# A change to a kernel

A Trainium2 kernel in raw Bass. Each change is traced through the code before it is run; then its result is given, and at the end why.

## The inputs

From the reference program:

~~~python
D_MODEL = 1024
BATCH = 1
SEQ = 256
DEPTH = 2
DEC_BATCH = 8
DEC_SEQ = 8
PAST_LEN = 2048
PAGE_SIZE = 128
N_MIXERS = 2
N_LAYERS_A = (DEPTH + 1) // 2
N_LAYERS_B = DEPTH // 2
A_HEADS = 8
A_KEY = 128
A_VAL = D_MODEL // A_HEADS
B_HEADS = 4
B_KEY = D_MODEL // 2 // B_HEADS
B_VAL = D_MODEL // B_HEADS
B_GATE_RANK = 16
B_GATE_NORMALIZER = 16.0
CHUNK = 16
MEM_LEN = 256
X_HEADS = 4
X_HEAD_DIM = D_MODEL // X_HEADS
N_EXPERTS = 16
N_GROUPS = 4
EXPERTS_PER_GROUP = N_EXPERTS // N_GROUPS
TOP_K = 2
D_EXPERT = 512
DN_ALPHA = (2 * DEPTH) ** 0.25
DN_BETA = (8 * DEPTH) ** -0.25
LN_EPS = 1e-5
RMS_EPS = 1e-6
A_IN = 2 * A_HEADS * A_KEY + A_HEADS * A_VAL + D_MODEL
B_IN = 2 * B_HEADS * B_KEY + B_HEADS * B_VAL + D_MODEL + B_GATE_RANK
kernel_name = "hgrn2_gla_memxattn_grouped_moe_step"
F32 = jnp.float32
_drawn_inputs = setup_inputs
def setup_inputs(seed: int = 0) -> dict:
    key = jax.random.key(seed)
    ks = iter(jax.random.split(key, 32))
    def nrm(shape, scale):
        return jax.random.normal(next(ks), shape, F32) * scale
    D = D_MODEL
    return {
        "x_prompt": nrm((BATCH, SEQ, D), 1.0),
        "x_sample": nrm((DEC_BATCH, DEC_SEQ, D), 1.0),
        "state_hgrn": nrm((N_LAYERS_A, DEC_BATCH, A_HEADS, A_KEY, A_VAL), 0.5),
        "state_gla": nrm((N_LAYERS_B, DEC_BATCH, B_HEADS, B_KEY, B_VAL), 1.0),
        "cache_mem_k": nrm((DEPTH, DEC_BATCH, MEM_LEN, X_HEADS, X_HEAD_DIM), 1.0),
        "cache_mem_v": nrm((DEPTH, DEC_BATCH, MEM_LEN, X_HEADS, X_HEAD_DIM), 1.0),
        "mem_prompt": nrm((BATCH, MEM_LEN, D), 1.0),
        "hgrn_w_in": nrm((N_LAYERS_A, D, A_IN), D ** -0.5),
        "hgrn_lb_logits": nrm((DEPTH + 1, A_HEADS * A_KEY), 0.1),
        "hgrn_norm_g": 1.0 + nrm((N_LAYERS_A, A_VAL), 0.02),
        "hgrn_w_out": nrm((N_LAYERS_A, A_HEADS * A_VAL, D), DN_BETA * (A_HEADS * A_VAL) ** -0.5),
        "gla_w_in": nrm((N_LAYERS_B, D, B_IN), D ** -0.5),
        "gla_w_gk2": nrm((N_LAYERS_B, B_GATE_RANK, B_HEADS * B_KEY), B_GATE_RANK ** -0.5),
        "gla_b_gk2": nrm((N_LAYERS_B, B_HEADS * B_KEY), 0.02),
        "gla_norm_g": 1.0 + nrm((N_LAYERS_B, B_VAL), 0.02),
        "gla_w_out": nrm((N_LAYERS_B, B_HEADS * B_VAL, D), DN_BETA * (B_HEADS * B_VAL) ** -0.5),
        "xattn_w_q": nrm((DEPTH, D, D), D ** -0.5),
        "xattn_w_kv": nrm((DEPTH, D, 2 * D), D ** -0.5),
        "xattn_w_o": nrm((DEPTH, D, D), DN_BETA * D ** -0.5),
        "router_w": nrm((D, N_EXPERTS), D ** -0.5),
        "router_bias": nrm((N_EXPERTS,), 0.01),
        "moe_w_gate": nrm((DEPTH, N_EXPERTS, D, D_EXPERT), D ** -0.5),
        "moe_w_up": nrm((DEPTH, N_EXPERTS, D, D_EXPERT), D ** -0.5),
        "moe_w_down": nrm((DEPTH, N_EXPERTS, D_EXPERT, D), DN_BETA * D_EXPERT ** -0.5),
        "ln_g": 1.0 + nrm((DEPTH, 3, D), 0.02),
        "ln_b": nrm((DEPTH, 3, D), 0.02),
    }
def setup_inputs(seed=0):
    import zlib
    import numpy as np
    out = dict(_drawn_inputs(seed))
    spreads = {}
    factors = {'hgrn_norm_g': 3.232, 'gla_b_gk2': 6.455, 'gla_norm_g': 8.0}
    for name, (base, spread) in spreads.items():
        noise = np.random.default_rng([zlib.crc32(name.encode()), seed]).standard_normal(out[name].shape)
        drawn = base * np.exp(spread * noise) if base else spread * noise
        out[name] = __import__('jax').numpy.asarray(drawn.astype(out[name].dtype))
    for name, factor in factors.items():
        out[name] = (out[name] * factor).astype(out[name].dtype)
    return out
~~~

## The kernel

This version passes the check below. Parts that the changes do not touch are left out, as marked.

~~~python
from contextlib import ExitStack
import concourse.bass as bass
from concourse import mybir
F32 = mybir.dt.float32
F32R = mybir.dt.float32r
I32 = mybir.dt.int32
U32 = mybir.dt.uint32
ACT = mybir.ActivationFunctionType
ALU = mybir.AluOpType
AX_X = mybir.AxisListType.X
P = 128
D = 1024
KT = D // P
# ... lines 14 to 17 left out
TILES = 3
# ... lines 19 to 22 left out
EXPERTS, GROUPS, EPG = 16, 4, 4
# ... lines 24 to 29 left out
NB = 512
# ... lines 31 to 43 left out
MR, MH = 8, 4
# ... lines 45 to 101 left out
def side_order(first, last):
    out = [(1 if first else -1, "cw", 0)]
    for j, (what, n) in sorted(SIDE.items()):
        if (what == "s" and first) or (what in "gt" and last):
            continue
        out.append((j, what, n))
# ... lines 108 to 115 stand in the diff
    return static if groups is None else groups * per + static
def decoder_step(nc, a):
    with ExitStack() as ctx:
        def sb(name, shape, dt=F32):
            return ctx.enter_context(nc.sbuf_tensor(name, shape, dt))
        def sem(name):
            return ctx.enter_context(nc.semaphore(name))
        with nc.sbuf_tensor("raw", [P, NR, 4, NB], F32) as raw:
            pass
        w_lo = sb("w_lo", [P, NR, 4, NB], F32R)
        with nc.sbuf_tensor("hi_raw", [P, NH, 4, NB], F32) as hi_raw:
            pass
        w_hi = sb("w_hi", [P, NH, 4, NB], F32R)
        x = sb("x", [P, TILES, D])
        xt_hi = sb("xt_hi", [P, KT, TILES * P], F32R)
        xt_lo = sb("xt_lo", [P, KT, TILES * P], F32R)
        ln_gb = sb("ln_gb", [P, 2, D])
        ident = sb("ident", [P, P])
# ... lines 134 to 136 left out
        before = sb("before", [P, P])
# ... lines 138 to 154 left out
        r_hi = sb("r_hi", [P, KT, EXPERTS], F32R)
        r_lo = sb("r_lo", [P, KT, EXPERTS], F32R)
# ... lines 157 to 160 left out
        mean_var = sb("mean_var", [P, TILES, 2])
        rstd = sb("rstd", [P, TILES])
# ... lines 163 to 165 left out
        ps = ctx.enter_context(nc.psum_tensor("ps", [P, 8, 512], F32))
# ... lines 167 to 173 left out
        for l in range(LAYERS):
            H, V, VB, _ = mixer_shape(l)
# ... lines 176 to 205 left out
        st_moe = stage("moe", {
# ... lines 207 to 209 left out
            "y_hi": ([P, D], F32R), "y_lo": ([P, D], F32R),
# ... lines 211 to 213 left out
            "sc": ([P, TILES, EXPERTS], F32), "sel": ([P, TILES, EXPERTS], F32),
            "pair": ([P, TILES, GROUPS, 6], F32), "gs": ([P, TILES, GROUPS], F32),
            "gm": ([P, TILES], F32), "g": ([P, TILES, GROUPS], F32),
            "r1": ([P, TILES, EXPERTS], F32), "r2": ([P, TILES, EXPERTS], F32), "r3": ([P, TILES, EXPERTS], F32),
            "m1": ([P, TILES], F32), "pos": ([P, TILES, GROUPS], F32), "p2": ([P, TILES, GROUPS], F32),
            "mc": ([P, 1], F32), "mc2": ([P, 1], F32)})
        loaded = [sem(f"w_loaded{i}") for i in range(MR)]
        w_high = sem("w_high")
        w_low = sem("w_low")
        w_used = sem("w_used")
        evac = [sem("evac0"), sem("evac1")]
        xt_ps, xt_h, xt_l, xt_pad = sem("xt_ps"), sem("xt_h"), sem("xt_l"), sem("xt_pad")
        v_high = sem("v_high")
        consts_in, consts = sem("consts_in"), sem("consts")
        ident_made = sem("ident_made")
# ... lines 229 to 235 stand in the diff
        mx_sig, mx_fg, mx_ln, mx_scan = sem("mx_sig"), sem("mx_fg"), sem("mx_ln"), sem("mx_scan")
        mx_lr, mx_lrc, mx_z, mx_min = sem("mx_lr"), sem("mx_lrc"), sem("mx_z"), sem("mx_min")
        hd_t, hd_e, hd_tab, hd_kp, hd_qp = sem("hd_t"), sem("hd_e"), sem("hd_tab"), sem("hd_kp"), sem("hd_qp")
        hd_lev, hd_carry, hd_sc, hd_tr = sem("hd_lev"), sem("hd_carry"), sem("hd_sc"), sem("hd_tr")
        hd_sel, hd_kt, hd_u, hd_mid, hd_end = sem("hd_sel"), sem("hd_kt"), sem("hd_u"), sem("hd_mid"), sem("hd_end")
        hd_kh, hd_kl, hd_km, hd_vh, hd_vl = sem("hd_kh"), sem("hd_kl"), sem("hd_km"), sem("hd_vh"), sem("hd_vl")
        hd_in, hd_os, hd_sa = sem("hd_in"), sem("hd_os"), sem("hd_sa")
        hd_o, hd_us, hd_ss = sem("hd_o"), sem("hd_us"), sem("hd_ss")
        hd_sq, hd_og, hd_ms, hd_ln, hd_r = sem("hd_sq"), sem("hd_og"), sem("hd_ms"), sem("hd_ln"), sem("hd_r")
        hd_y, hd_hi, hd_fin = sem("hd_y"), sem("hd_hi"), sem("hd_fin")
        s0_in = [sem("s0_in0"), sem("s0_in1"), sem("s0_in2")]
        s0_out = [sem("s0_out0"), sem("s0_out1"), sem("s0_out2")]
        s_out = [sem("s_out0"), sem("s_out1")]
        at_z = sem("at_z")
        at_v = [sem(f"at_v{i}") for i in range(7)]
        at_tr, at_ka, at_kv = sem("at_tr"), sem("at_ka"), sem("at_kv")
        at_sc, at_max, at_exp, at_p = sem("at_sc"), sem("at_max"), sem("at_exp"), sem("at_p")
        at_vs, at_pt, at_pta, at_ptv, at_pv = sem("at_vs"), sem("at_pt"), sem("at_pta"), sem("at_ptv"), sem("at_pv")
        at_ona, at_onv, at_ot, at_oh, at_ol = sem("at_ona"), sem("at_onv"), sem("at_ot"), sem("at_oh"), sem("at_ol")
        rt_w, rt_c, rt_ps, rt_e, rt_g, rt_pos, rt_n, rt_comb = sem("rt_w"), sem("rt_c"), sem("rt_ps"), sem("rt_e"), sem("rt_g"), sem("rt_pos"), sem("rt_n"), sem("rt_comb")
        mo = [{k: sem(f"mo{l}_{k}") for k in (
# ... lines 257 to 295 left out
        def _(sp):
            def load(k, groups, src, dst=None):
# ... lines 298 to 305 left out
                sp.dma_start(raw[:, slot_of(k)] if dst is None else dst, src).then_inc(loaded[slot_of(k)], 16)
# ... lines 307 to 314 left out
            def dense(first, last, groups):
                for k in range(first, last):
                    l = 0 if k < CHUNKS0 else 1
                    n = k - keys_no(l)
                    if 0 <= n < KV_CHUNKS:
                        kind, n = ("k", n) if n < BATCHES else ("v", n - BATCHES + NH)
                        load(k, groups, memory(l, kind, n), raw[:, slot_of(k)].rearrange("p (t u) c -> p t u c", u=2))
                        if (kind, n) == ("k", 3):
                            values(l, 0)
                        elif (kind, n) == ("k", BATCHES - 1):
                            values(l, 1)
                            values(l, 2)
                        elif (kind, n) == ("v", 4):
                            sp.wait_ge(at_sc, 3 * l + 2)
                            values(l, 5)
                    else:
                        k2 = k - l * KV_CHUNKS - (KV_CHUNKS if n >= KV_CHUNKS else 0)
                        w, col = block_source(k2 // 2)
                        load(k, groups, chunk_of(w, col, k2 % 2))
                        if n == KV_CHUNKS + 1:
                            sp.wait_ge(at_sc, 3 * l + 3)
                            for n in range(6, BATCHES):
                                values(l, n)
# ... lines 338 to 363 left out
            for l in range(LAYERS):
                H, V, VB, _ = mixer_shape(l)
# ... lines 366 to 411 left out
        def _(pool):
            steps = [0]
            def link(ins):
                steps[0] += 1
                ins.then_inc(pool_step, 1)
                pool.wait_ge(pool_step, steps[0])
# ... lines 418 to 472 left out
            def load_ln(q):
                if q:
                    pool.wait_ge(ln_done, TILES * q)
                pool.dma_start(ln_gb[:, 0, :], a["ln_g"][q // 3, q % 3].partition_broadcast(P)).then_inc(ln_in, 16)
                pool.dma_start(ln_gb[:, 1, :], a["ln_b"][q // 3, q % 3].partition_broadcast(P)).then_inc(ln_in, 16)
# ... lines 478 to 548 left out
            for l in range(LAYERS):
                H, V, VB, _ = mixer_shape(l)
# ... lines 551 to 577 left out
        def _(act):
            splits = [0]
            def split(k, groups):
# ... lines 581 to 591 left out
                nc.scalar.activation(hi_at(hi_slot(k)), raw_at(r), ACT.Copy).then_inc(w_high, 1)
            def split_expert(l, j, g, first):
# ... lines 594 to 596 left out
                nc.scalar.activation(hi_at(j % MH), raw_at(j % MR), ACT.Copy).then_inc(w_high, 1)
            def split_next(n, g):
# ... lines 599 to 601 left out
                nc.scalar.activation(hi_at(hi_slot(k)), raw_at(slot_of(k)), ACT.Copy).then_inc(w_high, 1)
# ... lines 603 to 608 left out
                act.wait_ge(w_used, at(chunk_no(db) + 2, groups, GCH))
                return nc.scalar.activation(out, ins, func, **kw)
            def transposed(u, tiles):
                for kt in range(KT):
# ... lines 613 to 622 stand in the diff
                act.wait_ge(mo[l]["read"], added)
                rows, aside = x[0:n, t, :], st_moe["h"][0:n].rearrange("p e f -> p (e f)")
                nc.scalar.activation(aside, rows, ACT.Copy, scale=-1.0 / D, accum_out=mean_var[0:n, t, 0:1]).then_inc(ln_mean, 1)
                act.wait_ge(ln_mean, TILES * l + t + 1)
                nc.scalar.activation(aside, rows, ACT.Square, bias=mean_var[0:n, t, 0:1], accum_out=mean_var[0:n, t, 1:2]).then_inc(ln_var, 1)
                act.wait_ge(ln_var, TILES * q + t + 1)
                rs = rstd[0:n, t:t + 1]
                nc.scalar.activation(rs, mean_var[0:n, t, 1:2], ACT.Ln, bias=ln_eps[0:n, 0:1], scale=1.0 / D).then_inc(act_step, 1)
                act.wait_ge(act_step, TILES * q + t + 1)
                nc.scalar.activation(rs, rs, ACT.Exp, scale=-0.5).then_inc(ln_rstd, 1)
            def turned(u, t):
                n = live(t)
                per = NB // n
                for half in range(KT // per):
                    act.wait_ge(xt_ps, turns(u, t) + half + 1)
                    nc.scalar.activation(xt_hi[:, per * half:per * (half + 1), t * P:t * P + n],
# ... lines 639 to 659 stand in the diff
                act.wait_ge(hd_t, c + 1 if l == 0 else 3)
                hs = slice(4 * c, 4 * c + 4)
                e, b = m["e"], m["b"][:, hs, :]
                nc.scalar.activation(e[:, 1, hs, :], e[:, 0, hs, :], ACT.Exp, scale=-gs)
# ... lines 664 to 668 left out
            def head_keys(l, h):
                m, n = st_mix[l], l * 8 + h
                act.wait_ge(hd_tr, n + 1)
                nc.scalar.activation(m["kt"][:, n % 2], ps[:, 2, 0:PROMPT], ACT.Copy).then_inc(hd_kt, 1)
                if h:
                    act.wait_ge(hd_km, n)
                nc.scalar.activation(high_low_keys(l)[0:96], ps[0:96, 2, PROMPT:2 * PROMPT].rearrange("p (f k) -> p f k", f=2), ACT.Copy).then_inc(hd_kh, 1)
            def head_rows(l, h):
                V, m, n = mixer_shape(l)[1], st_mix[l], l * 8 + h
                act.wait_ge(hd_in, n + 1)
                nc.scalar.activation(m["os"][:, 0], ps[:, 5, 0:2 * V], ACT.Copy).then_inc(hd_os, 1)
            def head_mid(l, h):
# ... lines 681 to 684 left out
                nc.scalar.activation(m["st"][:, n % 2, 0:V], ps[:, 3, 0:V], ACT.Copy).then_inc(hd_mid, 1)
# ... lines 686 to 693 left out
            def head_norm(l, h):
# ... lines 695 to 703 left out
                nc.scalar.activation(xt_hi[:, h * VB:(h + 1) * VB, 0:NT], m["y"][:], ACT.Copy).then_inc(hd_hi, 1)
# ... lines 705 to 707 left out
            for db in range(KV_BLOCKS):
# ... lines 709 to 711 left out
                block_out(db, None, st_kv["out"][:, par], ps[:, 4 * par:4 * par + 2, :], ACT.Copy).then_inc(evac[par], 1)
# ... lines 713 to 715 left out
            nc.scalar.activation(r_hi[:], router[:], ACT.Copy).then_inc(rt_w, 1)
# ... lines 717 to 719 left out
            for l in range(LAYERS):
# ... lines 721 to 725 left out
                def decay_args():
                    act.wait_ge(mx_lr, 1)
                    nc.scalar.activation(m["lr_t"], ps[0:16, 7, 0:NT], ACT.Copy).then_inc(mx_lrc, 1)
# ... lines 729 to 736 left out
                for nb in range(IN_BLOCKS[l]):
# ... lines 738 to 747 left out
                    elif kind == "v":
# ... lines 749 to 755 left out
                        nc.scalar.activation(m["v"][64:P, 2, c * NB:(c + 1) * NB], ps[0:64, 4 * par + 2, :], ACT.Copy).then_inc(v_high, 1)
# ... lines 757 to 787 left out
                for c in range(2):
# ... lines 789 to 791 left out
                    nc.scalar.activation(t_["qs"][:, 4 * c:4 * c + 4, :, 0:8], ps[:, b4:b4 + 4, PROMPT:NT].rearrange("p c (b i) -> p c b i", b=8),
                                         ACT.Copy).then_inc(evac[d2 % 2], 1)
                def keys_out(n):
                    for s in (0, 2):
# ... lines 796 to 798 left out
                        nc.scalar.activation(t_["kt"][:, n % KT_SLOTS, 2 * s:2 * s + 2, :], ps[:, key_bank(n, s), :].rearrange("p (b m) -> p b m", b=2),
                                             ACT.Copy).then_inc(at_ka, 1)
# ... lines 801 to 808 left out
                def prompt_pt(r):
                    act.wait_ge(at_pt, 8 * l + r + 1)
                    nc.scalar.activation(t_["pt"][:, r % 2, :, (r // 2) * P:(r // 2 + 1) * P],
                                         ps[:, (0, 1, 6, 7)[r], :].rearrange("p (h q) -> p h q", h=XH), ACT.Copy).then_inc(at_pta, 1)
                def samples_pt(r):
                    act.wait_ge(at_pt, 8 * l + 4 + 2 * r + 1)
                    nc.scalar.activation(t_["pts"][:, r, 0], ps[:, 6 - 2 * r, :].rearrange("p (h s) -> p h s", h=XH), ACT.Copy).then_inc(at_pta, 1)
                def rows_out(r):
# ... lines 817 to 820 left out
                    nc.scalar.activation(t_["rows"][:, r, 0:NB], ps[:, 6 - 2 * r, :], ACT.Copy).then_inc(at_ona, 1)
                def rows_back(r):
                    act.wait_ge(at_ot, 2 * l + r + 1)
                    nc.scalar.activation(xt_hi[:, :, PROMPT + 32 * r:PROMPT + 32 * r + 32].rearrange("p k (b i) -> p k b i", b=4),
                                         ps[:, 2 - 2 * r:4 - 2 * r, :].rearrange("p a (k b i) -> p (a k) b i", k=4, b=4)[:, :, :, 0:8],
                                         ACT.Copy).then_inc(at_oh, 1)
# ... lines 827 to 840 left out
                for c in range(2):
                    act.wait_ge(at_pv, 2 * l + c + 1)
                    nc.scalar.activation(xt_hi[:, 4 * c:4 * c + 4, 0:PROMPT], ps[:, 2 - 2 * c:4 - 2 * c, :].rearrange("p a (b q) -> p (a b) q", b=2),
                                         ACT.Copy).then_inc(at_oh, 1)
# ... lines 845 to 856 left out
                layer_norm(3 * l + 1, 3 + 3 * l, True)
                m, s = st_moe, mo[l]
                g0 = 0 if groups is None else groups
                for j in range(2):
                    split_expert(l, j, g0, True)
                act.wait_ge(rt_ps, 2 * l + 1)
                nc.scalar.activation(m["rt"][:], ps[0:EXPERTS, 4, 0:TILES * P], ACT.Copy).then_inc(rt_c, 1)
                act.wait_ge(rt_ps, 2 * l + 2)
                nc.scalar.activation(m["sc"][:].rearrange("p t e -> p (t e)"), ps[:, 5, 0:TILES * EXPERTS], ACT.Exp, scale=-1.0).then_inc(rt_e, 1)
                for j in range(2, MH):
                    split_expert(l, j, g0, True)
                def side(i, what, n, k, bank_no=7):
                    if what == "s":
# ... lines 870 to 872 left out
                    if what == "cw":
                        nc.scalar.activation(m["cw"][:], bank[:, 0:EPG], ACT.Copy).then_inc(s["read"], 1)
                    elif what == "pt":
                        nc.scalar.activation(m["pick_t"][:], bank[:, 0:TILES * P], ACT.Copy).then_inc(s["read"], 1)
                    elif what == "g":
                        nc.scalar.activation(m["xg"][:, n * NB:(n + 1) * NB], bank, ACT.Copy).then_inc(s["read"], 1)
                    else:
                        nc.scalar.activation(xt_hi[:, 4 * n:4 * n + 4, 0:P], bank.rearrange("p (k s) -> p k s", k=4), ACT.Copy).then_inc(s["xgh"], 1)
                def sums_out(g):
                    act.wait_ge(w_used, at(base, g, GCH))
                    nc.scalar.activation(m["y_hi"][:].rearrange("p (a c) -> p a c", a=2), ps[:, 4:6, :], ACT.Copy).then_inc(s["yh"], 1)
                def visit(i, first, last_one):
                    g = i if groups is None else groups + i
# ... lines 886 to 888 left out
                    for j in range(GCH):
# ... lines 890 to 894 left out
                        if j in T_AFTER:
                            e = T_AFTER[j]
                            act.wait_ge(s["t"], i * EPG + e + 1)
                            nc.scalar.activation(m["ht_hi"][:, e % 2], ps[:, 6, :].rearrange("p (k s) -> p k s", k=4), ACT.Copy).then_inc(s["hth"], 1)
# ... lines 899 to 901 left out
                        if first and 4 <= j < 4 + TILES:
                            act.wait_ge(s["xl"], TILES)
                            nc.scalar.activation(x[:, j - 4, :], x[:, j - 4, :], ACT.Copy, scale=ALPHA).then_inc(s["scaled"], 1)
# ... lines 905 to 931 left out
        def _(dve):
            splits, steps = [0], [0]
            def link(ins):
                steps[0] += 1
                ins.then_inc(dve_step, 1)
                dve.wait_ge(dve_step, steps[0])
            def split(k, groups):
                dve.wait_ge(w_high, at(k + 1, groups, GCH))
                nc.vector.tensor_tensor(lo_at(slot_of(k)), raw_at(slot_of(k)), hi_at(hi_slot(k)).bitcast(F32), ALU.subtract).then_inc(w_low, 1)
            def split_expert(k, j, g):
                dve.wait_ge(w_high, at(k + 1, g, GCH))
                nc.vector.tensor_tensor(lo_at(j % MR), raw_at(j % MR), hi_at(j % MH).bitcast(F32), ALU.subtract).then_inc(w_low, 1)
            def split_next(n, g):
                k = CHUNKS0 + n
                dve.wait_ge(w_high, at(k + GCH + 1, g, GCH))
                nc.vector.tensor_tensor(lo_at(slot_of(k)), raw_at(slot_of(k)), hi_at(hi_slot(k)).bitcast(F32), ALU.subtract).then_inc(w_low, 1)
# ... lines 948 to 954 left out
            def transposed(u, tiles):
                for kt in range(KT):
                    dve.wait_ge(xt_h, 8 * u + kt + 1)
                    nc.vector.tensor_tensor(xt_lo[:, kt, 0:tiles * P], ps[:, kt % 4, 0:tiles * P],
                                            xt_hi[:, kt, 0:tiles * P].bitcast(F32), ALU.subtract).then_inc(xt_l, 1)
# ... lines 960 to 968 left out
            def samples_pad(src):
                nc.vector.tensor_copy(xt_hi[:, :, NT:TILES * P], src).then_inc(xt_pad, 1)
            def tile_stats(t, c):
                n = live(t)
                return nc.vector.bn_stats(stats[0:n, t, 6 * c:6 * c + 6], x[0:n, t, c * NB:(c + 1) * NB])
# ... lines 974 to 983 left out
                link(ins)
            def tile_norm(q, t):
                n = live(t)
# ... lines 987 to 998 stand in the diff
                dve.wait_ge(ln_mean, TILES * l + t + 1)
                if t:
                    dve.wait_ge(ln_done, TILES * q + t)
                aside = st_moe["xg"][0:n, :]
                link(nc.vector.scalar_tensor_tensor(out=aside, in0=x[0:n, t, :], scalar=mean_var[0:n, t, 0:1], in1=ln_gb[0:n, 0, :],
                                                    op0=ALU.add, op1=ALU.mult))
# ... lines 1005 to 1037 stand in the diff
            nc.vector.memset(x[64:P, 2, :], 0.0).then_inc(x_pad, 1)
            transposed(0, 2)
            split_ahead(-1, None)
            for db in range(KV_BLOCKS):
                split_ahead(db, None)
                if db == 1:
# ... lines 1044 to 1049 left out
                    nc.vector.tensor_tensor(lb_rows[:], lb_rows[:], lb_tmp[:].unsqueeze(1).to_broadcast([P, 3, 8]), ALU.subtract).then_inc(consts, 1)
            transposed(1, TILES)
            dve.wait_ge(xt_l, 16)
            samples_pad(xt_lo[:, :, PROMPT:NT].bitcast(F32))
            dve.wait_ge(consts, 5)
            link(nc.vector.tensor_tensor(lb_tmp[:], lb_rows[:, 0, :], lb_rows[:, 1, :], ALU.add))
            link(nc.vector.tensor_tensor(lb_tmp[:], lb_tmp[:], lb_rows[:, 2, :], ALU.add))
# ... lines 1057 to 1061 left out
            nc.vector.tensor_tensor(r_lo[:], router[:], r_hi[:].bitcast(F32), ALU.subtract).then_inc(rt_w, 1)
            groups = None
            for l in range(LAYERS):
# ... lines 1065 to 1069 left out
                def scan(hh):
                    nc.vector.tensor_tensor_scan(m["b"][:, hh, :], carry[:], m["b"][:, hh, :], 0.0, ALU.mult, ALU.add).then_inc(mx_scan, 1)
                def gate_args(c):
                    hs = slice(4 * c, 4 * c + 4)
                    dve.wait_ge(mx_scan, 8 * l + 4 * c + 4)
                    for off, size, mid in ((0, CH, CH // 2), (PROMPT, 8, 4)):
                        end = PROMPT if off == 0 else NT
                        b, lo, hi = (x[:, hs, off:end].rearrange("p h (c i) -> p h c i", i=size) for x in (m["b"], m["e"][:, 0], m["e"][:, 3]))
# ... lines 1078 to 1102 left out
                for nb in range(IN_BLOCKS[l]):
# ... lines 1104 to 1125 left out
                    if kind == "f":
# ... lines 1127 to 1132 left out
                        nc.vector.tensor_scalar(m["k"][:, hs, :], m["b"][:, hs, :], -1.0, 1.0, ALU.mult, ALU.add).then_inc(mx_fg, 1)
                    if kind == "v":
                        dve.wait_ge(v_high, 2 * l + c + 1)
                        cols = m["v"][64:P, 2, c * NB:(c + 1) * NB]
                        nc.vector.tensor_tensor(cols, cols, ps[64:P, 4 * par + 2, :], ALU.add).then_inc(evac[par], 1)
# ... lines 1138 to 1184 left out
                def values_low():
# ... lines 1186 to 1188 left out
                    nc.vector.tensor_tensor(out[32:64, 1, :], v[96:P, 2, :], out[96:P, 0, :].bitcast(F32), ALU.subtract).then_inc(hd_vl, 1)
                def head_end(h):
# ... lines 1191 to 1195 left out
                    nc.vector.scalar_tensor_tensor(out=st[:, V:2 * V], in0=st[:, 0:V], scalar=m["d128"][:, h, 1:2],
                                                   in1=ps[:, 3, V:2 * V], op0=ALU.mult, op1=ALU.add).then_inc(hd_end, 1)
# ... lines 1198 to 1204 left out
                def head_out(h):
# ... lines 1206 to 1212 left out
                    nc.vector.tensor_tensor(xt_hi[:, rows, NT:TILES * P], m["y"][:, :, PROMPT:NT], xt_hi[:, rows, PROMPT:NT].bitcast(F32), ALU.subtract).then_inc(hd_fin, 1)
                def head_states(h, turns_of):
                    n = 8 * l + h
                    for f in turns_of:
                        dve.wait_ge(hd_us, us_done(l, h) + f + 1)
                        per = NB // V
# ... lines 1219 to 1256 left out
                        nc.vector.tensor_copy(t_["kt"][:, n % KT_SLOTS, 2 * s:2 * s + 2, :],
                                              ps[:, key_bank(n, s), :].rearrange("p (b m) -> p b m", b=2)).then_inc(at_kv, 1)
                def row_max(t, banks, scored):
# ... lines 1260 to 1262 left out
                    nc.vector.tensor_scalar(t_["mx"][:, t, :], t_["rs"][:, t, :], -float(D // XH) ** -0.5, None, ALU.mult).then_inc(at_max, 1)
# ... lines 1264 to 1275 left out
                def rows_out(r):
# ... lines 1277 to 1280 left out
                    nc.vector.tensor_copy(t_["rows"][:, r, NB:D], ps[:, 7 - 2 * r, :]).then_inc(at_onv, 1)
                def rows_back(r):
# ... lines 1283 to 1287 left out
                    nc.vector.tensor_tensor(xt_hi[:, :, NT + 32 * r:NT + 32 * r + 32].rearrange("p k (b i) -> p k b i", b=4), bank, high, ALU.subtract).then_inc(at_ol, 1)
# ... lines 1289 to 1308 left out
                for c in range(2):
                    dve.wait_ge(at_oh, 4 * l + c + 1)
                    nc.vector.tensor_tensor(xt_lo[:, 4 * c:4 * c + 4, 0:PROMPT], ps[:, 2 - 2 * c:4 - 2 * c, :].rearrange("p a (b q) -> p (a b) q", b=2),
                                            xt_hi[:, 4 * c:4 * c + 4, 0:PROMPT].bitcast(F32), ALU.subtract).then_inc(at_ol, 1)
# ... lines 1313 to 1318 left out
                split(splits[0], groups)
                splits[0] += 1
                rows_out(1)
                rows_back(1)
# ... lines 1323 to 1330 stand in the diff
                split_expert(base, 0, g0)
                dve.wait_ge(rt_e, l + 1)
                inverse(m["sc"][:])
                V_ = nc.vector
                link(V_.tensor_tensor(m["sel"][:], m["sc"][:], r_bias[:].unsqueeze(1).to_broadcast([P, TILES, EXPERTS]), ALU.add))
                sel = m["sel"][:].rearrange("p t (g e) -> p t g e", g=GROUPS)
                V_.tensor_tensor(m["pair"][:, :, :, 0:3], sel[:, :, :, 0:3], sel[:, :, :, 1:4], ALU.add)
                V_.tensor_tensor(m["pair"][:, :, :, 3:5], sel[:, :, :, 0:2], sel[:, :, :, 2:4], ALU.add)
                link(V_.tensor_tensor(m["pair"][:, :, :, 5:6], sel[:, :, :, 0:1], sel[:, :, :, 3:4], ALU.add))
# ... lines 1340 to 1379 left out
                def side(i, what, n, k, bank_no=7):
                    bank = ps[:, bank_no, :]
                    if what == "s":
# ... lines 1383 to 1385 left out
                        V_.tensor_tensor(cols, cols, bank[0:rows], ALU.add).then_inc(s["read"], 1)
                    elif what == "pt":
# ... lines 1388 to 1394 left out
                        V_.tensor_scalar(u_slot[:], u_slot[:], -float(P), None, ALU.add).then_inc(s["step"], 1)
                    elif what == "t":
                        dve.wait_ge(s["xgh"], 2 * i + n + 3)
                        V_.tensor_tensor(xt_lo[:, 4 * n:4 * n + 4, 0:P], bank.rearrange("p (k s) -> p k s", k=4),
                                         xt_hi[:, 4 * n:4 * n + 4, 0:P].bitcast(F32), ALU.subtract).then_inc(s["read"], 1)
                def sums_out(i):
                    dve.wait_ge(s["yh"], i)
                    V_.tensor_tensor(m["y_lo"][:].rearrange("p (a c) -> p a c", a=2), ps[:, 4:6, :],
                                     m["y_hi"][:].rearrange("p (a c) -> p a c", a=2).bitcast(F32), ALU.subtract).then_inc(s["yl"], 1)
                def visit(i, first, last_one):
# ... lines 1405 to 1408 left out
                    for j in range(GCH):
# ... lines 1410 to 1414 left out
                        if j in T_AFTER:
                            e = T_AFTER[j]
                            dve.wait_ge(s["hth"], i * EPG + e + 1)
                            V_.tensor_tensor(m["ht_lo"][:, e % 2], ps[:, 6, :].rearrange("p (k s) -> p k s", k=4),
                                             m["ht_hi"][:, e % 2].bitcast(F32), ALU.subtract).then_inc(s["htl"], 1)
# ... lines 1420 to 1460 left out
                if l == 0:
                    turned(4, 1)
                    turned(4, 2)
                    dve.wait_ge(xt_l, turns(4, 2) + 1)
# ... lines 1465 to 1467 left out
        def _(pe):
            mm = nc.tensor.matmul
            def three(out, hi_w, lo_w, hi_x, lo_x, start, stop, x_moves, shared=False):
                for n, (w, v) in enumerate(((hi_w, hi_x), (hi_w, lo_x), (lo_w, hi_x)) if x_moves else
                                           ((hi_w, hi_x), (lo_w, hi_x), (hi_w, lo_x))):
                    lhs, rhs = (w, v) if x_moves else (v, w)
                    ins = mm(out, lhs, rhs, start=start and n == 0, stop=stop and n == 2, skip_group_check=shared)
                return ins
            def tile_products(par, r, rh, kc, kt, t):
                start, stop = kt == 0, kt == KT - 1
                if t == 2:
                    if kt:
                        mm(ps[0:64, 4 * par + 2, :], xt_hi[:, kt, PROMPT:NT], w_lo[:, r, kc, :], start=False, stop=False)
                    ins = mm(ps[:, 4 * par + 2, :], xt_hi[:, kt, PROMPT:TILES * P], w_hi[:, rh, kc, :], start=start, stop=stop)
                    if kt == 0:
                        ins = mm(ps[0:64, 4 * par + 2, :], xt_hi[:, kt, PROMPT:NT], w_lo[:, r, kc, :], start=False, stop=False)
# ... lines 1484 to 1490 stand in the diff
                for half in range(2):
                    k = chunk_no(db) + half
                    pe.wait_ge(w_low, at(k + 1, groups, GCH))
# ... lines 1494 to 1499 stand in the diff
                                cols = slice(n * P, (n + 1) * P)
                                ins = three(ps[:, 4 * par + n, 0:NT], w_hi[:, rh, kc, cols], w_lo[:, r, kc, cols],
                                            xt_hi[:, kt, 0:NT], xt_lo[:, kt, 0:NT], start, stop, True)
                        else:
                            for t in range(tiles):
                                ins = tile_products(par, r, rh, kc, kt, t)
                    ins.then_inc(w_used, 1)
# ... lines 1507 to 1515 left out
            def second_half(db, groups, heads):
# ... lines 1517 to 1520 left out
                    pe.wait_ge(hd_fin, heads[0] + kt // heads[1] + 1)
                    for t in range(TILES):
                        ins = tile_products(db % 2, slot_of(k), hi_slot(k), kc, kt, t)
# ... lines 1524 to 1540 stand in the diff
            def keep_busy(count, bank):
                pe.wait_ge(rt_w, 1)
                rows = r_hi[:].rearrange("p k e -> p (k e)")
# ... lines 1544 to 1570 stand in the diff
                        pe.wait_ge(xt_l, 8 * u + kt - 3)
                    for t in range(tiles):
                        ins = nc.tensor.transpose(ps[:, kt % 4, t * P:(t + 1) * P], src[:, t, kt * P:(kt + 1) * P], ident[:])
                    ins.then_inc(xt_ps, 1)
                pe.wait_ge(xt_l, 8 * u + 8)
# ... lines 1576 to 1627 left out
            def head_output(l, h):
                H, V, VB, _ = mixer_shape(l)
# ... lines 1630 to 1652 left out
            def head_samples(l, h, turns_of):
                V, VB, m, n = mixer_shape(l)[1], mixer_shape(l)[2], st_mix[l], l * 8 + h
                per = NB // V
# ... lines 1656 to 1669 left out
            def head_mean(l, h):
                H, V, VB, _ = mixer_shape(l)
# ... lines 1672 to 1691 left out
            for l in range(LAYERS):
                H, V, VB, _ = mixer_shape(l)
# ... lines 1694 to 1729 left out
                for h in range(H):
# ... lines 1731 to 1743 left out
                    if h == 0:
                        keep_busy(9 if l == 0 else 5, 4)
                    head_samples(l, h, (0, 1))
                half_tile(last, groups, 0, 1, (8 * l, VB))
                if l == 1:
                    head_samples(l, H - 1, (2, 3))
                half_tile(last, groups, 0, 2, (8 * l, VB))
                head_mean(l, H - 1)
# ... lines 1752 to 1758 stand in the diff
                t_ = st_att
                def keys_in(n):
                    k = keys_no(l) + n
                    pe.wait_ge(loaded[slot_of(k)], at(16 * loads_of(k), groups, 16 * GCH // MR))
                    rows = raw[:, slot_of(k)].rearrange("p (t u) c -> p t (u c)", u=2)
                    for s in range(4):
                        if n == KT_SLOTS and s >= 2:
                            pe.wait_ge(at_exp, 4 * l + 2)
                        elif n:
                            pe.wait_ge(at_ka if s % 2 == 0 else at_kv, key_copies(l, n - 1, s))
                        for b2 in range(2):
                            for mh in range(2):
                                ins = nc.tensor.transpose(ps[:, key_bank(n, s), b2 * MEM + mh * P:b2 * MEM + (mh + 1) * P],
                                                          rows[:, mh, (2 * s + b2) * P:(2 * s + b2 + 1) * P], ident[:])
# ... lines 1773 to 1856 left out
                sample_values(1)
                samples_rows(1)
                pe.wait_ge(at_ol, 4 * (l + 1))
                dense(db + 4, groups, "N")
# ... lines 1861 to 1866 stand in the diff
                m, s = st_moe, mo[l]
                pe.wait_ge(rt_c, l + 1)
                for t in range(TILES):
                    ins = nc.tensor.transpose(ps[:, 5, t * EXPERTS:(t + 1) * EXPERTS], m["rt"][:, t * P:(t + 1) * P], ident[0:EXPERTS, 0:EXPERTS])
                ins.then_inc(rt_ps, 1)
                m, s = st_moe, mo[l]
                keep_busy(12, 6)
# ... lines 1874 to 1880 left out
                keep_busy(15, 6)
# ... lines 1882 to 1910 left out
                def visit(i, first, last_one):
# ... lines 1912 to 1915 left out
                    for j, (what, e, half) in enumerate(MOE_ORDER):
                        hi, lo = hi_at(j % MH), lo_at(j % MR)
# ... lines 1918 to 1950 left out
                for k, (what, n, bank) in enumerate((("g", 0, 7), ("g", 1, 6), ("t", 0, 2), ("t", 1, 3))):
# ... lines 1952 to 1958 left out
                keep_busy(9, 0)
                for n in range(6):
                    side(nl + 1, "s", n, nl * 12 + 13 + n, (7, 6, 0, 1, 2, 3)[n])
                groups = nl + 1 if groups is None else groups + nl + 1
                if l == 0:
                    db = first_block(1)
                    def turn_next(t):
                        pe.wait_ge(ln_done, TILES * 2 + t + 1)
                        n = live(t)
                        per = NB // n
                        for kt in range(KT):
                            ins = nc.tensor.transpose(ps[:, turn_bank0(4, t) + kt // per, (kt % per) * n:(kt % per + 1) * n], x[0:n, t, kt * P:(kt + 1) * P], ident[0:n, 0:n])
                            if kt % per == per - 1:
                                ins.then_inc(xt_ps, 1)
                    def first_values(t, half):
                        k = chunk_no(db) + half
                        pe.wait_ge(w_low, at(k + 1, groups, GCH))
                        pe.wait_ge(xt_l, turns(4, t) + half + 1 if t < 2 else turns(4, t) + 1)
# ... lines 1977 to 1979 left out
                    keep_busy(14, 4)
# ... lines 1981 to 1983 left out
                    keep_busy(7, 2)
# ... lines 1985 to 2015 left out
~~~

## The check

Each version is built for the chip and then run in the instruction-level simulator with its race detector on. The run must end, and the outputs must be finite and agree with the reference within bounds. A version can fail by a data race, a semaphore race, a deadlock, NaN or inf, wrong values, a read of memory that it has not written, or a refusal by the build. The simulator fills memory that was never written with NaN and refuses most reads of bytes that still belong to an earlier tile.

## Change 1, to the kernel above

~~~diff
--- before.py
+++ after.py
@@ -108,8 +108,11 @@
     return out
 def live(t):
     return P if t < 2 else NT - 2 * P
+NORM_ORDER = (2, 0, 1)
+def nth(q, t):
+    return TILES * q + (NORM_ORDER.index(t) if q % 3 < 2 else t)
 def turns(u, t):
-    return 16 + 5 * (u - 2) + 2 * t
+    return 16 + 5 * (u - 2) + (2 * t if u == 4 else (1, 3, 0)[t])
 def turn_bank0(u, t):
     return (4, 6, 3)[t] if u == 4 else (0, 2, 7)[t]
 def at(static, groups, per):
@@ -229,7 +232,7 @@
         mem_in, x_in, x_pad = sem("mem_in"), sem("x_in"), sem("x_pad")
         kv_out = [sem("kv_out0"), sem("kv_out1")]
         ln_tile = sem("ln_tile")
-        ln_mean = sem("ln_mean")
+        ln_mean, ln_half = sem("ln_mean"), sem("ln_half")
         ln_in, ln_var, ln_rstd, ln_done = sem("ln_in"), sem("ln_var"), sem("ln_rstd"), sem("ln_done")
         dve_step, act_step, pool_step = sem("dve_step"), sem("act_step"), sem("pool_step")
         y_out = sem("y_out")
@@ -613,10 +616,10 @@
                     act.wait_ge(xt_ps, 8 * u + kt + 1)
                     nc.scalar.activation(xt_hi[:, kt, 0:tiles * P], ps[:, kt % 4, 0:tiles * P], ACT.Copy).then_inc(xt_h, 1)
             def tile_rstd(q, t):
-                act.wait_ge(ln_var, TILES * q + t + 1)
+                act.wait_ge(ln_var, nth(q, t) + 1)
                 rs = rstd[0:live(t), t:t + 1]
                 nc.scalar.activation(rs, rs, ACT.Ln).then_inc(act_step, 1)
-                act.wait_ge(act_step, TILES * q + t + 1)
+                act.wait_ge(act_step, nth(q, t) + 1)
                 nc.scalar.activation(rs, rs, ACT.Exp, scale=-0.5).then_inc(ln_rstd, 1)
             def tile_sums(l, t, added):
                 n, q = live(t), 3 * l + 2
@@ -639,21 +642,20 @@
                                          ps[:, turn_bank0(u, t) + half, :].rearrange("p (k s) -> p k s", s=n), ACT.Copy).then_inc(xt_h, 1)
             def layer_norm(q, u, moe=False):
                 def rows_hi(t):
-                    act.wait_ge(ln_done, TILES * q + t + 1)
+                    act.wait_ge(ln_done, nth(q, t) + 1)
                     nc.scalar.activation(st_moe["xn_hi"][:, t, :], x[:, t, :], ACT.Copy).then_inc(mo[q // 3]["xh"], 1)
+                tile_rstd(q, 2)
+                turned(u, 2)
+                if moe:
+                    rows_hi(2)
                 tile_rstd(q, 0)
-                tile_rstd(q, 1)
-                if u:
-                    turned(u, 0)
                 if moe:
                     rows_hi(0)
-                tile_rstd(q, 2)
-                if u:
-                    turned(u, 1)
-                    turned(u, 2)
+                turned(u, 0)
+                tile_rstd(q, 1)
+                turned(u, 1)
                 if moe:
                     rows_hi(1)
-                    rows_hi(2)
             def gate_exps(l, c):
                 H, V, VB, gs = mixer_shape(l)
                 m = st_mix[l]
@@ -987,12 +989,14 @@
                 link(nc.vector.bn_aggr(mean_var[0:n, t, :], stats[0:n, t, :]))
                 nc.vector.tensor_scalar(rstd[0:n, t:t + 1], mean_var[0:n, t, 1:2], LN_EPS, None, ALU.add).then_inc(ln_var, 1)
                 dve.wait_ge(ln_in, 32 * (q + 1))
-                xt = x[0:n, t, :]
-                link(nc.vector.scalar_tensor_tensor(out=xt, in0=xt, scalar=mean_var[0:n, t, 0:1], in1=ln_gb[0:n, 0, :],
-                                                    op0=ALU.subtract, op1=ALU.mult))
-                dve.wait_ge(ln_rstd, TILES * q + t + 1)
-                nc.vector.scalar_tensor_tensor(out=xt, in0=xt, scalar=rstd[0:n, t:t + 1], in1=ln_gb[0:n, 1, :],
-                                               op0=ALU.mult, op1=ALU.add).then_inc(ln_done, 1)
+                parts = ((0, NB), (NB, D)) if t == NORM_ORDER[-1] else ((0, D),)
+                for a0, a1 in parts:
+                    xt = x[0:n, t, a0:a1]
+                    link(nc.vector.scalar_tensor_tensor(out=xt, in0=xt, scalar=mean_var[0:n, t, 0:1], in1=ln_gb[0:n, 0, a0:a1],
+                                                        op0=ALU.subtract, op1=ALU.mult))
+                    dve.wait_ge(ln_rstd, nth(q, t) + 1)
+                    nc.vector.scalar_tensor_tensor(out=xt, in0=xt, scalar=rstd[0:n, t:t + 1], in1=ln_gb[0:n, 1, a0:a1],
+                                                   op0=ALU.mult, op1=ALU.add).then_inc(ln_done if a1 == D else ln_half, 1)
             def tile_scale(l, t):
                 n, q = live(t), 3 * l + 2
                 dve.wait_ge(ln_in, 32 * (q + 1))
@@ -1005,33 +1009,34 @@
                 dve.wait_ge(ln_rstd, TILES * q + t + 1)
                 nc.vector.scalar_tensor_tensor(out=x[0:n, t, :], in0=aside, scalar=rstd[0:n, t:t + 1], in1=ln_gb[0:n, 1, :],
                                                op0=ALU.mult, op1=ALU.add).then_inc(ln_done, 1)
-            def turned(u, t):
+            def turned(u, t, halves=(0, 1)):
                 n = live(t)
                 per = NB // n
-                for half in range(KT // per):
+                for half in halves[0:KT // per]:
                     dve.wait_ge(xt_h, turns(u, t) + half + 1)
                     hi = xt_hi[:, per * half:per * (half + 1), t * P:t * P + n]
                     nc.vector.tensor_tensor(xt_lo[:, per * half:per * (half + 1), t * P:t * P + n],
                                             ps[:, turn_bank0(u, t) + half, :].rearrange("p (k s) -> p k s", s=n), hi.bitcast(F32), ALU.subtract).then_inc(xt_l, 1)
             def block_norm(db, groups, q, u):
                 par = db % 2
-                for t in range(TILES):
-                    if t < 2:
-                        dve.wait_ge(ln_tile, 2 * (q - q // 3) + t + 1)
+                for n, t in enumerate(NORM_ORDER):
+                    if n < 2:
+                        dve.wait_ge(ln_tile, 2 * (q - q // 3) + n + 1)
                     else:
+                        turned(u, 2)
                         dve.wait_ge(w_used, at(chunk_no(db) + 2, groups, GCH))
                     ins = add_tile(db, t, 1)
-                    if t == 2:
+                    if n == 2:
                         ins.then_inc(evac[par], 1)
                         dve.wait_ge(evac[par], db // 2 + 1)
                     else:
                         link(ins)
                     link(tile_stats(t, 1))
                     tile_norm(q, t)
-                    if t == 1:
-                        turned(u, 0)
-                turned(u, 1)
-                turned(u, 2)
+                turned(u, 0, (0,))
+                turned(u, 1, (0,))
+                turned(u, 0, (1,))
+                turned(u, 1, (1,))
             def inverse(t):
                 link(nc.vector.tensor_scalar(t, t, 1.0, None, ALU.add))
                 link(nc.vector.reciprocal(t, t))
@@ -1323,8 +1328,8 @@
                 add_block(db + 4, groups)
                 block_norm(db + 5, groups, 3 * l + 1, 3 + 3 * l)
                 m, s = st_moe, mo[l]
-                for t in range(TILES):
-                    dve.wait_ge(s["xh"], t + 1)
+                for n, t in enumerate(NORM_ORDER):
+                    dve.wait_ge(s["xh"], n + 1)
                     nc.vector.tensor_tensor(m["xn_lo"][:, t, :], x[:, t, :], m["xn_hi"][:, t, :].bitcast(F32), ALU.subtract).then_inc(s["xl"], 1)
                 base = CHUNKS0 if l == 0 else CHUNKS1
                 g0 = 0 if groups is None else groups
@@ -1484,7 +1489,7 @@
                     return ins
                 toks = slice(t * P, (t + 1) * P)
                 return three(ps[:, 4 * par + t, :], w_hi[:, rh, kc, :], w_lo[:, r, kc, :], xt_hi[:, kt, toks], xt_lo[:, kt, toks], start, stop, False)
-            def dense(db, groups, mode, tiles=TILES):
+            def dense(db, groups, mode, tiles=TILES, u=None):
                 par = db % 2
                 if db >= 2:
                     pe.wait_ge(evac[par], db // 2)
@@ -1494,6 +1499,8 @@
                     r, rh = slot_of(k), hi_slot(k)
                     for kc in range(4):
                         kt = 4 * half + kc
+                        if u is not None:
+                            rows_ready(u, kt)
                         start, stop = kt == 0, kt == KT - 1
                         if mode == "T":
                             for n in range(4):
@@ -1524,17 +1531,17 @@
                 ins.then_inc(w_used, 1)
             def tile_block(db, groups, t):
                 par = db % 2
-                if t == 0:
+                if t == NORM_ORDER[0]:
                     pe.wait_ge(evac[par], db // 2)
                 for half in range(2):
                     k = chunk_no(db) + half
-                    if t == 0:
+                    if t == NORM_ORDER[0]:
                         pe.wait_ge(w_low, at(k + 1, groups, GCH))
                     r, rh = slot_of(k), hi_slot(k)
                     for kc in range(4):
                         kt = 4 * half + kc
                         ins = tile_products(par, r, rh, kc, kt, t)
-                if t < 2:
+                if t != NORM_ORDER[-1]:
                     ins.then_inc(ln_tile, 1)
                 else:
                     ins.then_inc(w_used, 2)
@@ -1544,27 +1551,31 @@
                 for n in range(count):
                     mm(ps[:, bank, :].rearrange("p (a c) -> p a c", a=4), rows, rows.unsqueeze(1).to_broadcast([P, 4, P]), start=True, stop=True)
             def turn(q, u, t):
-                pe.wait_ge(ln_done, TILES * q + t + 1)
                 n = live(t)
                 per = NB // n
                 for kt in range(KT):
-                    ins = nc.tensor.transpose(ps[:, (0, 2, 7)[t] + kt // per, (kt % per) * n:(kt % per + 1) * n], x[0:n, t, kt * P:(kt + 1) * P], ident[0:n, 0:n])
+                    if t == NORM_ORDER[-1] and kt == 0:
+                        pe.wait_ge(ln_half, q - q // 3 + 1)
+                    elif kt == (4 if t == NORM_ORDER[-1] else 0):
+                        pe.wait_ge(ln_done, nth(q, t) + 1)
+                    ins = nc.tensor.transpose(ps[:, turn_bank0(u, t) + kt // per, (kt % per) * n:(kt % per + 1) * n], x[0:n, t, kt * P:(kt + 1) * P], ident[0:n, 0:n])
                     if kt % per == per - 1:
                         ins.then_inc(xt_ps, 1)
-                if t == 2:
-                    keep_busy(5, 5 if q % 3 < 2 else 4)
-                    pe.wait_ge(xt_l, turns(u, t) + 1)
+                    if t == NORM_ORDER[-1] and kt == 3:
+                        keep_busy(3, 6)
             def block_norm(db, groups, q, u):
+                tile_block(db, groups, 2)
                 tile_block(db, groups, 0)
+                turn(q, u, 2)
                 tile_block(db, groups, 1)
                 pe.wait_ge(evac[(db - 1) % 2], (db - 1) // 2 + 1)
-                if q % 3 == 0:
-                    keep_busy(9, 7)
                 turn(q, u, 0)
-                tile_block(db, groups, 2)
+                keep_busy(9, 6)
                 turn(q, u, 1)
-                keep_busy(18 if q % 3 == 0 else 20, 7)
-                turn(q, u, 2)
+                keep_busy(3, 6)
+            def rows_ready(u, kt):
+                if kt % 4 == 0:
+                    pe.wait_ge(xt_l, 16 + 5 * (u - 2) + (3 if kt == 0 else 5))
             def transpose_in(u, src, tiles):
                 for kt in range(KT):
                     if kt >= 4:
@@ -1752,7 +1763,7 @@
                 db = last
                 second_half(db, groups, (8 * l, VB))
                 block_norm(db + 1, groups, 3 * l, 2 + 3 * l)
-                dense(db + 2, groups, "T")
+                dense(db + 2, groups, "T", u=2 + 3 * l)
                 dense(db + 3, groups, "T")
                 for d in (db + 2, db + 3):
                     pe.wait_ge(evac[d % 2], d // 2 + 1)
@@ -1861,6 +1872,7 @@
                 block_norm(db + 5, groups, 3 * l + 1, 3 + 3 * l)
                 pe.wait_ge(rt_w, 2)
                 for kt in range(KT):
+                    rows_ready(3 + 3 * l, kt)
                     ins = three(ps[0:EXPERTS, 4, 0:TILES * P], r_hi[:, kt, :], r_lo[:, kt, :], xt_hi[:, kt, :], xt_lo[:, kt, :],
                                 kt == 0, kt == KT - 1, True)
                 ins.then_inc(rt_ps, 1)
~~~

### Trace

1. Hunks in order.
- `NORM_ORDER`, `nth`, `turns`: tile order 2, 0, 1 when `q % 3 < 2`; new `xt_ps`/`xt_h` indices for u other than 4.
- New semaphore `ln_half`.
- ACT `tile_rstd`: waits on `ln_var`, `act_step` through `nth`.
- ACT `layer_norm`: new order of `tile_rstd`, `turned`, `rows_hi`; touches `rstd`, `xt_hi`, `xn_hi`, banks 7, 0-3.
- DVE `tile_norm`: tile 1 normalised in two column halves; `ln_half`, `ln_done`.
- DVE `turned(halves)` and `block_norm`: new order; `ln_tile`, `evac`, `xt_l`.
- DVE `xn_lo` loop in the new order.
- PE `dense(u)`: calls `rows_ready`.
- PE `tile_block`: first and last tile renamed.
- PE `turn`, `block_norm`, `rows_ready`: `keep_busy` moves to bank 6; the closing `xt_l` wait is removed.
- PE callers: `dense(db + 2, ..., u)` and the router loop.

2. Counters. `nth(q,2)=3q`, `nth(q,0)=3q+1`, `nth(q,1)=3q+2`. DVE raises `ln_var` and `ln_done` once per tile in order 2, 0, 1, and ACT raises `act_step` and `ln_rstd` in the same order. For q=2 and 5 `nth` is `3q+t`, as `tile_sums` and `tile_scale` expect. `ln_half` rises once per `block_norm`; `q - q//3 + 1` gives 1, 2, 3, 4 for q = 0, 1, 3, 4. These agree.

3. `turns`, with B = 16+5(u-2), so B = 16, 21, 31, 36 for u = 2, 3, 5, 6. `live(2)` is 64, so `per` = 8 and tile 2 makes one increment. PE raises `xt_ps` to B+1 (tile 2), B+2 and B+3 (tile 0), B+4 and B+5 (tile 1). ACT waits `turns+half+1`: B+1; B+2, B+3; B+4, B+5, and raises `xt_h` in that order. DVE raises `xt_l` in the order tile 2, t0h0, t1h0, t0h1, t1h1. `rows_ready` at kt=0 waits for B+3, which covers tile 2 and both first halves (kt 0-3); kt=4 waits for B+5, which covers all. The operands of `dense` and the router are guarded, and the total stays five per u.

4. Deadlock? PE: `tile_block` 2 and 0 raise `ln_tile`; `turn(2)` needs `ln_done` 3q+1. DVE n=0 needs `ln_tile` and `ln_rstd` from `tile_rstd(q,2)`, which needs only DVE's `ln_var`. ACT `turned(u,2)` needs `turn(2)`, then `tile_rstd(q,0)` releases DVE n=1. DVE n=2 needs `xt_h` B+1 (given) and `w_used` from `tile_block(1)`. ACT `turned(u,0)` needs `turn(0)`, which needs `ln_done` 3q+2 from n=1. `tile_rstd(q,1)` follows, then `ln_half`, then `turn(1)`. DVE's `turned(u,1,(0,))` needs `xt_h` B+4, which ACT gives after `xt_ps` B+4. Every wait has its increment upstream.

5. Which banks? The turns use banks 0-1 (tile 0), 2-3 (tile 1) and 7. `turn(0)` waits on `evac[(db-1)%2]`, the previous block's evacuation, before it writes banks 0-1. That fits odd db, with the previous block in banks 0-2 and the current in 4 (tile 0), 5 (tile 1), 6 (tile 2). The values of `last` and `db` are left out. Bank 7 for `turn(2)` now comes earlier and before that `evac` wait; previous-block N products use only banks 0-2, and the last attention reader of bank 7 (`rows_out`) precedes `rows_back` on DVE, covered by `pe.wait_ge(at_ol, 4 * (l + 1))`. The mixer's use of bank 7 is left out.

6. `keep_busy(·, 6)` overwrites tile 2's products. They are read by `add_tile(db, 2, 1)` at n=0, linked, and `turn(2)` waited on the `ln_done` that follows. All three calls come after that. The next writer of bank 6 is PE itself, and the Trainium skill, "TensorE: Matmul & The Clock Gate", states that matmuls start and finish in program order. Closed.

7. Is `xt_hi`/`xt_lo` overwritten while PE still reads it? ACT `turned(u,2)` writes `xt_hi[:, :, 256:320]` after `xt_ps` B+1, whose transpose follows `tile_block(2)` in PE order. `tile_block(0)` and `(1)` read columns 0:128 and 128:256 only. `turned(u,0)` follows `turn(0)`, after all three blocks. The semaphore chain orders each overwrite.

8. The removed wait. `pe.wait_ge(xt_l, turns(u, 2) + 1)` formerly meant all five `xt_l` increments, so every ACT and DVE read of banks 0-3 and 7 had finished before PE went on. Now PE goes on at kt=0 with only B+3. Which banks does it write then?
- Router: bank 4, partitions 0:16. Its last reader is `add_tile(db,0,1)`, covered by `ln_done` 3q+2. At kt=4 B+5 is awaited, so later work is covered. Bank 5 waits on `rt_c`.
- `dense(db + 2, groups, "T", u)`: here `db = last` and `block_norm` ran on `db + 1`. By step 5 `db+1` is odd, so `db+2` is even and `par = 0`. Mode T writes `ps[:, 4 * par + n, 0:NT]` for n = 0..3, banks 0, 1, 2, 3, all at kt=0.

9. Is that write ordered against the second halves? Tile 0 half 1 sits in bank 1 and tile 1 half 1 in bank 3. DVE reads them in `turned(u,0,(1,))` and `turned(u,1,(1,))`, increments B+4 and B+5. ACT reads bank 3 for `xt_h` B+5. For u=2, PE waits for `xt_l >= 19` at kt=0 and then writes banks 1 and 3; the DVE reads that raise 20 and 21 are not awaited. The other waits in `dense`: `evac[0]` concerns the earlier even block. `w_low` at `k+1` comes from DVE's `split`; if that split is issued on DVE after `block_norm`, DVE program order would place it after the bank reads, but the lines that issue splits around the mixer's `block_norm` (974-983, 1219-1256) are left out. The printed `split_ahead(db, ...)` calls and the multi-slot weight ring issue splits a block ahead, so the first chunk of `db+2` is split before the end of `block_norm(db+1)` on the printed evidence.

10. The parity needs a second test. With even `db+1`, the current block would occupy banks 0-2, and the passing code's `turn(0)` into banks 0-1 would clobber tile 1's products in bank 1 after waiting only for `ln_done` of tile 0; `tile_block(2)` into bank 2 would clash with `turn(1)`. The router's bank 4 and old `keep_busy(5, 5)` also match an odd block. Parity stands, so `par = 0` for `db+2`.

11. Consequence. The Trainium skill, "PSUM — Partial Sum Buffer", says a TensorE write and a VectorE or ScalarE read on one bank and quadrant must be separated by a semaphore. The matmuls at n=1 and n=3, kt=0, write columns 0:320 of banks 1 and 3, the bytes that DVE has still to read. No printed wait separates them. Wrong `xt_lo` values could follow, but the unordered pair comes first.

12. Remaining places. `rows_hi(2)` reads all of `x[:, 2, :]`, padded by the `x_pad` memset. `xn_lo` waits `xh` in ACT's order 2, 0, 1. The half-tile transposes kt 0-3 read columns 0:512 after `ln_half`, while DVE writes 512:1024. No new dtype or space.

13. Weighing. Counts and waits agree, and no cycle appears. The fault met first should be in layer 0, at `dense(db + 2, groups, "T", u=2)`: PE writes banks 1 and 3 after `xt_l >= 19` while the second-half reads are unordered. Only a late `w_low` split in unprinted lines could cover it. The forecast is a data race.

Verdict before the run: it fails with a data race (chance of passing: 22 in 100).

### Result

The version failed with a data race.

~~~text
PsumBankConflict: PSUM bank conflict (core 0): PE WRITE(ps) and the earlier DVE READ(ps) both use PSUM bank 1, partitions 0-31, and nothing orders them: the earlier instruction is DVE instruction #294 and engine PE is only synchronized with DVE instructions through #293.
Prior Instruction I-4009 : DVE TensorTensor wait:S[xt_h]>=19 out=[dt.float32r@xt_lo_set+1536:[[3072, 128], [384, 4], [1, 128]]] in=[dt.float32@ps_set+512:[[4096, 128], [1, 512]], dt.float32@xt_hi_set+1536:[[3072, 128], [384, 4], [1, 128]]] op=AluOpType.subtract  update:S[xt_l]++1
Current Instruction I-7825 :  PE Matmult out=[dt.float32@ps_set+512:[[4096, 128], [1, 320]]] in=[dt.float32r@xt_hi_set:[[3072, 128], [1, 320]], dt.float32r@w_hi_set+128:[[6144, 128], [1, 128]]] start_tensor_calc=True stop_tensor_calc=False tile_size=(128, 128) tile_position=(0, 0) 
~~~

## Trying a fix

Step 9 found it: DVE #294 is `turned(2, 0, (1,))`, whose `xt_h` wait is 17+1+1 = 19; the matmul at `w_hi_set+128` is n=1, kt=0 into bank 1. `rows_ready` covers only #293; bank 3 has the same gap. Banks 1 and 3 need B+5.

~~~diff
--- before.py
+++ after.py
@@ -1498,11 +1498,14 @@
                     pe.wait_ge(w_low, at(k + 1, groups, GCH))
                     r, rh = slot_of(k), hi_slot(k)
-                    for kc in range(4):
+                    steps = [(kc, range(4)) for kc in range(4)]
+                    if u is not None and half == 0:
+                        steps = [(kc, banks) for banks in ((0, 2), (1, 3)) for kc in range(4)]
+                    for kc, banks in steps:
                         kt = 4 * half + kc
                         if u is not None:
-                            rows_ready(u, kt)
+                            rows_ready(u, kt + 4 * banks[0])
                         start, stop = kt == 0, kt == KT - 1
                         if mode == "T":
-                            for n in range(4):
+                            for n in banks:
                                 cols = slice(n * P, (n + 1) * P)
                                 ins = three(ps[:, 4 * par + n, 0:NT], w_hi[:, rh, kc, cols], w_lo[:, r, kc, cols],
~~~

Banks 0 and 2 are released by `xt_l` B+3, so their kt 0-3 products still start early. Banks 1 and 3 start only after B+5, the last DVE read. Each bank keeps its kt order and its single start, and `w_used` still rises on the last matmul issued. The router writes bank 4 and needs no change. The main risk is a second fault hidden in the later norms, whose surroundings are partly left out. Chance of passing: 83 in 100.

The patched version passed the check.

The pass bears out the cause: the second halves' DVE reads are now awaited before banks 1 and 3 are written, which cures the fault; the patched version was not run on a chip. "Banks 1 and 3 need B+5" is too strong: bank 1's last DVE read raises B+4, so only bank 3 needs B+5. For those two banks the first-half products no longer overlap the remaining reads.

## Why change 1 failed

By the Trainium skill, "PSUM — Partial Sum Buffer", two engines on one bank and quadrant need a semaphore between them. Before the change `pe.wait_ge(xt_l, turns(u, t) + 1)` after tile 2 covered all five reads. On a chip, accesses that overlap would raise a collision error and could leave wrong values in `xt_lo`; the matmul could also overwrite unread transposes.

The trace in hindsight. Steps 8 and 9 decided it and hold. Steps 5 and 10 inferred par=0 for `db + 2` with values left out; the write at `ps_set+512` confirms it. Step 9 left open whether the `w_low` split in left-out lines gave cover; the message settles that it did not. The bank 3 pair of step 9 is the same fault, not reported; the patched version closes it with the same wait.

To carry over. When a wait for all evacuations of PSUM is replaced by a partial wait so that the next matmuls start early, list the PSUM banks and quadrants that they write before the full count is awaited. Check that each access to them by another engine is ordered before the write, by the awaited count or by another wait.
